# A change to a kernel

A Trainium2 kernel in raw Bass. Each change is traced through the code before it is run; then its result is given, and at the end why.

## The inputs

From the reference program:

~~~python
D_MODEL = 1024
BATCH = 1
SEQ = 512
DEPTH = 2
N_A_LAYERS = DEPTH // 2
N_B_LAYERS = DEPTH - N_A_LAYERS
PLE_DIM = 256
NORM_EPS = 1e-6
DN_HEADS = 8
DN_DK = 128
DN_DV = 128
DN_CONV = 4
DN_CHUNK = 64
DN_QK = DN_HEADS * DN_DK
DN_V = DN_HEADS * DN_DV
DN_IN = 2 * DN_QK + 2 * DN_V + 2 * DN_HEADS
DIL_CONFIGS = ((128, 1), (512, 4), (2048, 16))
N_ATT_GROUPS = len(DIL_CONFIGS)
HEAD_DIM = 128
Q_PER_GROUP = 4
KV_PER_GROUP = 2
Q_REP = Q_PER_GROUP // KV_PER_GROUP
ATT_BLOCK = 128
ALIBI_MAX = 8.0
Q_WIDTH = N_ATT_GROUPS * Q_PER_GROUP * HEAD_DIM
KV_WIDTH = N_ATT_GROUPS * 2 * KV_PER_GROUP * HEAD_DIM
ATT_OUT = Q_PER_GROUP * HEAD_DIM
MOE_GROUPS = 4
MOE_EXPERTS_PER_GROUP = 8
MOE_EXPERTS = MOE_GROUPS * MOE_EXPERTS_PER_GROUP
MOE_TOPK = 2
MOE_HIDDEN = 512
MOE_BLOCK = 128
kernel_name = 'yoco_deltanet_dilated_hmoe'
~~~

The reference program's inputs, by name, type and shape:

~~~text
x: float32 [1, 512, 1024]
p: float32 [2, 1, 512, 256]
a_norm: float32 [1, 1024]
a_w_in: float32 [1, 1024, 4112]
a_conv: float32 [1, 4, 3072]
a_A_log: float32 [1, 8]
a_dt_bias: float32 [1, 8]
a_o_norm: float32 [1, 128]
a_w_out: float32 [1, 1024, 1024]
kv_norm: float32 [1024]
w_kv: float32 [1024, 1536]
k_norm: float32 [3, 128]
b_norm: float32 [1, 1024]
b_w_q: float32 [1, 1024, 1536]
b_q_norm: float32 [1, 3, 128]
b_w_out: float32 [1, 512, 1024]
ffn_norm: float32 [2, 1024]
w_router_group: float32 [2, 1024, 4]
b_router_group: float32 [2, 4]
w_router_expert: float32 [2, 1024, 32]
b_router_expert: float32 [2, 32]
w1: float32 [2, 32, 1024, 512]
w3: float32 [2, 32, 1024, 512]
w2: float32 [2, 32, 512, 1024]
ple_norm: float32 [2, 1024]
w_ple_gate: float32 [2, 1024, 1024]
w_ple_proj: float32 [2, 256, 1024]
~~~

## The kernel

This version passes the check below. Parts that the changes do not touch are left out, as marked.

~~~python
from contextlib import ExitStack
import concourse.bass as bass
from concourse import mybir
import numpy as np
F32 = mybir.dt.float32
BF16 = mybir.dt.bfloat16
F32R = mybir.dt.float32r
I32 = mybir.dt.int32
ACT = mybir.ActivationFunctionType
ALU = mybir.AluOpType
AX = mybir.AxisListType
P = 128
D = 1024
SEQ = 512
NT = SEQ // P
DC = D // P
HALF = 512
EPS = 1e-6
PLE = 256
HEADS, DK = 8, 128
# ... lines 21 to 96 left out
def prefetch_experts(sp, k, layer, slots=range(RING)):
# ... lines 98 to 128 left out
def store_rows(sp, k, layer, tiles, settled):
    for t in tiles:
        sp.wait_ge(*settled[t])
        sp.dma_start(k.rows[layer][t * P:(t + 1) * P, :], k.H[:, t, :]).then_inc(k.s_rows, 16)
# ... lines 133 to 138 left out
def gate(k, layer, half):
# ... lines 140 to 146 left out
def norm_semaphores(k, tag):
    s = Net()
    (s.ss, s.var, s.std, s.rstd, s.turned, s.xnT, s.xnT_odd) = (
        k.sem(f"{tag}_{name}") for name in ("ss", "var", "std", "rstd", "turned", "xnT", "xnT_odd"))
# ... lines 151 to 155 left out
def norm_chunk(pe, s, c):
    pe.wait_ge(s.xnT_odd if c % 2 else s.xnT, c // 2 + 1)
def norm_scalar(act, k, s, gain, fresh=True, meanwhile=None, banks=DC):
# ... lines 159 to 162 left out
    for c in range(1, DC, 2):
        act.wait_ge(s.turned, c + 1)
        act.activation(k.xnT[:, c, :], k.bank[c % banks][:, :], ACT.Copy, scale=gain[:, c:c + 1]).then_inc(s.xnT_odd, 1)
def norm_scalar_rows(act, k, s, arrived=None, tiles=range(0, NT, 2)):
    for t in tiles:
        if arrived:
            act.wait_ge(*arrived[t])
        act.activation(k.xn[:, t, :], k.H[:, t, :], ACT.Square, accum_out=k.ss[:, t:t + 1]).then_inc(s.ss, 1)
    act.wait_ge(s.var, 1)
    act.activation(k.std[:, :], k.var[:, :], ACT.Sqrt).then_inc(s.std, 1)
    act.wait_ge(s.rstd, 1)
    for t in range(1, NT, 2):
        act.activation(k.xn[:, t, :], k.H[:, t, :], ACT.Copy, scale=k.rstd[:, t:t + 1]).then_inc(s.xn_odd, 1)
def load_sqrt_table(act, k):
    act.activation(k.scrap[:, :], k.eps, ACT.Sqrt)
def norm_vector(dve, k, s, gain, fresh=True, banks=DC):
    if fresh:
        norm_vector_rows(dve, k, s)
    for c in range(0, DC, 2):
        dve.wait_ge(s.turned, c + 1)
        dve.tensor_scalar(k.xnT[:, c, :], k.bank[c % banks][:, :], gain[:, c:c + 1], None,
                          ALU.mult).then_inc(s.xnT, 1)
def norm_vector_rows(dve, k, s, arrived=None, tiles=range(1, NT, 2)):
# ... lines 186 to 192 left out
    dve.tensor_scalar(k.var[:, :], k.ss[:, :], 1.0 / D, EPS, ALU.mult, ALU.add).then_inc(s.var, 1)
    dve.wait_ge(s.std, 1)
    dve.reciprocal(k.rstd[:, :], k.std[:, :]).then_inc(s.rstd, 1)
    dve.wait_ge(s.rstd, 1)
    for t in range(0, NT, 2):
        dve.tensor_scalar(k.xn[:, t, :], k.H[:, t, :], k.rstd[:, t:t + 1], None, ALU.mult).then_inc(s.xn, 1)
def squares_scalar(act, k, s, t, out):
    act.activation(out, k.H[:, t, :], ACT.Square, accum_out=k.ss[:, t:t + 1]).then_inc(s.ss, 1)
# ... lines 201 to 203 left out
def variance(dve, k, s, by_scalar, by_vector):
    dve.wait_ge(s.ss_odd, by_vector)
    dve.wait_ge(s.ss, by_scalar)
    dve.tensor_scalar(k.var[:, :], k.ss[:, :], 1.0 / D, EPS, ALU.mult, ALU.add).then_inc(s.var, 1)
# ... lines 208 to 210 left out
def inverse_deviation(dve, k, s):
    dve.wait_ge(s.std, 1)
    dve.reciprocal(k.rstd[:, :], k.std[:, :]).then_inc(s.rstd, 1)
def raw_chunk_scalar(act, k, s, c, gain, banks):
    act.wait_ge(s.turned, c + 1)
    act.activation(k.xnT[:, c, :], k.bank[c % banks][:, :], ACT.Copy, scale=gain[:, c:c + 1]).then_inc(s.xnT_odd, 1)
def raw_chunk_vector(dve, k, s, c, gain, banks):
    dve.wait_ge(s.turned, c + 1)
    dve.tensor_scalar(k.xnT[:, c, :], k.bank[c % banks][:, :], gain[:, c:c + 1], None, ALU.mult).then_inc(s.xnT, 1)
# ... lines 220 to 248 left out
ROW_CHUNK = DC - 1
# ... lines 250 to 253 left out
def input_scalar(act, k, g):
    for t in range(0, NT, 2):
        act.wait_ge(*g.x[t])
        act.activation(k.xn[:, t, :], k.H[:, t, :], ACT.Square, accum_out=k.ss[:, t:t + 1]).then_inc(g.ss, 1)
# ... lines 258 to 261 left out
    act.activation(k.xnT[:, ROW_CHUNK, :], k.bank[ROW_CHUNK][:, :], ACT.Copy,
                   scale=k.g_a[:, ROW_CHUNK:DC]).then_inc(g.raw, 1)
    act.wait_ge(g.spread, 1)
    act.activation(deviations_row(k), k.bank[ROW_CHUNK][:, :], ACT.Copy).then_inc(g.row, 1)
def input_vector(dve, k, g):
# ... lines 267 to 272 left out
    dve.tensor_scalar(k.var[:, :], k.ss[:, :], 1.0 / D, EPS, ALU.mult, ALU.add).then_inc(g.var, 1)
    dve.wait_ge(g.std, 1)
    dve.reciprocal(k.rstd[:, :], k.std[:, :]).then_inc(g.rstd, 1)
    dve.wait_ge(g.rstd, 1)
    dve.wait_ge(g.consts, 16)
    for t in range(NT):
        dve.tensor_scalar(diagonal(k)[:, t, :], k.ident, k.rstd[:, t:t + 1], None, ALU.mult).then_inc(g.diag, 1)
    dve.wait_ge(g.gain, 16)
    dve.wait_ge(g.row, 1)
    for c in range(ROW_CHUNK):
        dve.wait_ge(g.turned, c + 2)
        dve.scalar_tensor_tensor(k.xnT[:, c, :], k.bank[c][:, :], k.g_a[:, c:c + 1], deviations_row(k), ALU.mult,
                                 ALU.mult).then_inc(g.xnT, 1)
    dve.wait_ge(g.raw, 1)
    dve.tensor_tensor(k.xnT[:, ROW_CHUNK, :], k.xnT[:, ROW_CHUNK, :], deviations_row(k), ALU.mult).then_inc(g.xnT, 1)
# ... lines 288 to 297 left out
        last = pe.matmul(k.bank[ROW_CHUNK][:, t * P:(t + 1) * P], k.ones, diagonal(k)[:, t, :], start=True, stop=True)
    last.then_inc(g.spread, 1)
def input_chunk(pe, g, c):
    pe.wait_ge(g.xnT, c + 1)
# ... lines 302 to 309 left out
        last = pe.matmul(k.bank[2 + j][part_of(j), :], k.w_ab[:, c, :], k.xnT[:, c, :], start=(c < PARTS),
                         stop=(c >= DC - PARTS), skip_group_check=True)
# ... lines 312 to 317 left out
        last = pe.matmul(k.bank[2][:, t * 2 * HEADS:(t + 1) * 2 * HEADS], k.by_gate[:, t * P:(t + 1) * P], k.folded[:, :],
                         start=True, stop=True)
    last.then_inc(g.ab, 1)
def gates_pool(pool, k, g):
# ... lines 322 to 324 left out
    for j in range(1, PARTS):
        if j > 1:
            pool.wait_ge(g.folds, j - 1)
        pool.tensor_tensor(k.folded[:, :], first, k.ident[:, part_of(j)], ALU.add).then_inc(g.folds, 1)
# ... lines 329 to 334 left out
def gates_scalar(act, k, g):
# ... lines 336 to 347 left out
    act.activation(k.beta[:, :, :], ab[:, :, 0:HEADS], ACT.Exp, scale=-1.0).then_inc(g.eb, 1)
    act.activation(k.sp[:, :, :], k.sp[:, :, :], ACT.Exp, scale=-1.0).then_inc(g.es, 1)
# ... lines 350 to 414 left out
def invert_blocks(pool, k, s, g):
    part = slice(64 * g, 64 * (g + 1))
    L = k.Lb[part, :].rearrange("p (i j) -> p i j", i=BLOCK)
    T = k.Tb[part, :].rearrange("p (i j) -> p i j", i=BLOCK)
# ... lines 419 to 422 left out
    for j in range(BLOCK - 1):
        below = BLOCK - 1 - j
        step = k.step[part, 0:below * (j + 1)].rearrange("p (i c) -> p i c", i=below)
# ... lines 426 to 433 left out
def delta(k, loads, following):
# ... lines 435 to 438 left out
    bank = k.bank
# ... lines 440 to 445 left out
    def joined(a, l, t=None):
        a = a[:, 0:NT * P // 2] if t is None else a[:, t * P // 2:(t + 1) * P // 2]
        return a.rearrange("p (n b) -> p n b", b=1 << l)
    low, high = slice(0, P // 2), slice(P // 2, P)
    sides = ((slice(0, P), slice(0, P)), (low, high))
    with nc_block(k) as block:
        @block.tensor
        def _(pe):
            def queries_keys(h):
                pe.wait_ge(s.qk_landed[h % 2], 16 * (h // 2 + 1))
                w = load_half_head(k, h, 0)[0].rearrange("p (c j n) -> p c j n", c=DC, j=2)
                for j in range(2):
                    if h:
                        pe.wait_ge(s.conv, 2 * h - 1 + j)
                    for c in range(DC):
                        if h == 0 and j == 0:
                            input_chunk(pe, g, c)
                        m = pe.matmul(bank[j][:, :], w[:, c, j, :], k.xnT[:, c, :], start=(c == 0), stop=(c == DC - 1))
# ... lines 464 to 466 left out
            def values_gates(h):
                pe.wait_ge(s.vz_landed[h % 2], 16 * (h // 2 + 1))
                w = load_half_head(k, h, 1)[0].rearrange("p (c j n) -> p c j n", c=DC, j=2)
                for j in range(2):
# ... lines 471 to 474 left out
                    for c in range(DC):
                        m = pe.matmul(bank[j][:, :], w[:, c, j, :], k.xnT[:, c, :], start=(c == 0), stop=(c == DC - 1))
# ... lines 477 to 479 left out
            def unit(u, chunks):
                n, t = u // NT, u % NT
                for c in chunks:
                    w = k.w_out_late[c] if n else R.flat(0)[:, c * HALF:(c + 1) * HALF]
# ... lines 484 to 634 left out
        def _(dve):
            def conv(x, out, at, arrived, stepped, finished, taps=range(CONV)):
                which, h = at
                tap = lambda n: k.conv_w[:, which, h * CONV + n:h * CONV + n + 1]
                for n in taps:
# ... lines 640 to 644 left out
                    ins = dve.scalar_tensor_tensor(out[:, n:], x[:, 0:SEQ - n], tap(CONV - 1 - n), out[:, n:],
                                                   ALU.mult, ALU.add)
# ... lines 647 to 717 left out
            def remainder(h, t):
                dve.wait_ge(s.tok, 2 * h + 2)
                dve.wait_ge(s.kS, 3 * h + t)
                dve.scalar_tensor_tensor(k.vb[:, t, :], tile(bank[2], t), head_of(k.beG, h)[:, t:t + 1], k.vb[:, t, :],
                                         ALU.mult, ALU.add).then_inc(s.r, 1)
            def recur(h):
# ... lines 724 to 744 left out
                for t in range(NT - 1):
# ... lines 746 to 749 left out
                    else:
                        dve.wait_ge(s.St, 3 * h + t)
                        dve.scalar_tensor_tensor(new, old, head_of(k.eGlast, h)[:, t:t + 1], tile(bank[4], t),
                                                 ALU.mult, ALU.add).then_inc(s.St, 1)
# ... lines 754 to 774 left out
            for u in range(2 * NT):
                dve.wait_ge(done, u + 1)
                out = k.H[:, u % NT, u // NT * HALF:(u // NT + 1) * HALF]
                dve.tensor_tensor(out, out, bank[OUT_BANKS[u]][:, :], ALU.add).then_inc(added, 1)
        @block.scalar
        def _(act):
# ... lines 781 to 801 left out
            def keys(h):
# ... lines 803 to 805 left out
                for j in range(2):
                    act.wait_ge(s.ln, 2 * h + j + 1)
                    act.activation(k.rnorm[:, j, :], k.rnorm[:, j, :], ACT.Exp, scale=-0.5).then_inc(s.rn, 1)
                act.wait_ge(s.clip, 2 * h + 1)
                act.activation(k.L[:, h, :, :], k.L[:, h, :, :], ACT.Exp, scale=-1.0).then_inc(s.dec, 1)
# ... lines 811 to 821 left out
            def root(h):
                act.wait_ge(s.oss, h + 1)
                act.activation(k.rnorm[:, 2, :], bank[2][:, :], ACT.Ln, bias=k.eps[:, 0:1],
                               scale=1.0 / DK).then_inc(s.ln_o, 1)
                act.wait_ge(s.ln_o, h + 1)
                act.activation(k.rnorm[:, 2, :], k.rnorm[:, 2, :], ACT.Exp, scale=-0.5).then_inc(s.rn_o, 1)
# ... lines 828 to 859 left out
        def _(sp):
# ... lines 861 to 867 left out
            def export(h):
                sp.wait_ge(s.L, h + 1)
                out = k.L_blocks[h // GROUP].rearrange("(r h t) (i j) -> h r i t j", r=per, h=GROUP, i=BLOCK)
                for r in range(per):
                    rows = slice(r * BLOCK, (r + 1) * BLOCK)
# ... lines 873 to 876 left out
            def scatter(group):
                sp.wait_ge(s.flipped, group + 1)
                for which, src in ((0, k.Tb), (1, k.Lb)):
                    for r in range(per):
                        rows = slice(r * BLOCK, (r + 1) * BLOCK)
                        out = k.inverses[which, GROUP * group:GROUP * (group + 1), :, rows, rows].rearrange(
                            "h t i j -> (h t) i j")
                        at = 64 * group + 16 * r
                        sp.dma_start(out, src[at:at + 16, :].rearrange("p (i j) -> p i j", i=BLOCK)).then_inc(s.returned, 16)
# ... lines 886 to 893 left out
            def w_out_first():
                sp.wait_ge(s.proj_qk, 2 * HEADS)
                sp.dma_start(R.flat(0).rearrange("p (h n) -> p h n", h=HEADS),
                             k.w_out[:, :, 0:HALF]).then_inc(R.landed[0], 16)
            def w_out_late(heads):
                for h in heads:
                    sp.dma_start(k.w_out_late[h], k.w_out[:, h, HALF:]).then_inc(s.w_late, 16)
# ... lines 901 to 929 left out
ROWS = P // 4
NSCORE = 4 * P
NEAR_STEPS = P + 3 * ROWS
# ... lines 933 to 938 left out
def key_semaphores(k, tag):
    s = feature_semaphores(k, tag)
    (s.ss, s.ss_odd, s.var, s.std, s.rstd, s.xn, s.xn_odd, s.turned, s.xnT, s.xnT_odd, s.vproj, s.v, s.xh, s.xh_odd, s.xq) = (
        k.sem(f"{tag}_{name}") for name in
        ("ss", "ss_odd", "var", "std", "rstd", "xn", "xn_odd", "turned", "xnT", "xnT_odd", "vproj", "v", "xh", "xh_odd",
# ... lines 944 to 965 left out
def root_logarithm(act, k, s, n, bank):
# ... lines 967 to 969 left out
    act.activation(k.rnorm[:, n % 2, :], bank[:, :], ACT.Ln, bias=k.eps, scale=1.0 / HD).then_inc(s.ln, 1)
def root_power(act, k, s, n):
    act.wait_ge(s.ln, n + 1)
    act.activation(k.rnorm[:, n % 2, :], k.rnorm[:, n % 2, :], ACT.Exp, scale=-0.5).then_inc(s.rn, 1)
# ... lines 974 to 981 left out
        out, bank, rnorm = in_residues(out), residues(bank[:, :]), residues(rnorm)
    else:
        bank = bank[:, :]
    dve.scalar_tensor_tensor(out, bank, gain, rnorm, ALU.mult, ALU.mult).then_inc(s.out, 1)
class Keys:
# ... lines 987 to 993 left out
    def tensor(self, pe):
        k, s, bank = self.k, self.s, self.k.bank
# ... lines 996 to 1000 left out
        def project(j, tokens):
            w = self.weights(j // KVPG)[:, :, j % KVPG * HD:(j % KVPG + 1) * HD]
            for c in range(DC):
                last = pe.matmul(bank[(j + 2) % 4][:, tokens], w[:, c, :], k.xnT[:, c, tokens], start=(c == 0), stop=(c == DC - 1))
# ... lines 1005 to 1007 left out
        for j in range(KVPG):
            project(j, slice(0, AHEAD * P))
# ... lines 1010 to 1017 left out
        pe.wait_ge(s.xnT, 1)
        pe.wait_ge(s.xnT_odd, 1)
        for j in range(KVPG):
            project(j, slice(AHEAD * P, SEQ)).then_inc(s.proj, 1)
        sums(0)
        for j in range(KVPG, self.heads):
# ... lines 1024 to 1027 left out
            project(j, slice(0, SEQ)).then_inc(s.proj, 1)
            sums(j - 1)
        w = k.ring[:, 3:3 + GROUPS, :].rearrange("p g (c n) -> p g c n", c=DC)[:, :, :, KVPG * HD:]
        for n, (strided, d) in enumerate(self.units()):
# ... lines 1032 to 1036 left out
            for c in range(DC):
                if strided:
                    last = pe.matmul(bank[6 + n % 2][:, :], k.xnT[:, c, d::4], w[:, 1:, c, :], start=(c == 0),
                                     stop=(c == DC - 1))
                else:
                    last = pe.matmul(bank[6 + n % 2][:, 0:KVPG * HD], k.xnT[:, c, d * P:(d + 1) * P], w[:, 0, c, :],
# ... lines 1043 to 1046 left out
    def scalar(self, act):
        k, s, bank = self.k, self.s, self.k.bank
        act.wait_ge(*k.left.summed)
        act.activation(k.xn_last[:, HALF:], k.H[:, AHEAD, HALF:], ACT.Square, accum_out=k.ss[:, 0:1]).then_inc(s.ss, 1)
        act.wait_ge(s.var, 1)
        act.activation(k.std[:, AHEAD:NT], k.var[:, AHEAD:NT], ACT.Sqrt).then_inc(s.std, 1)
        act.wait_ge(s.rstd, 1)
        act.activation(k.xn_last[:, 0:HALF], k.H[:, AHEAD, 0:HALF], ACT.Copy, scale=k.rstd[:, AHEAD:NT]).then_inc(s.xn_odd, 1)
        act.wait_ge(s.turned, 2)
        for c in range(4):
            last = act.activation(k.xnT[:, 4 + c, AHEAD * P:], bank[7][:, c * P:(c + 1) * P], ACT.Copy,
                                  scale=k.g_kv[:, 4 + c:5 + c])
# ... lines 1059 to 1068 left out
        for c in range(DC):
            act.activation(k.xhT[:, c, :], k.xhT[:, c, :], ACT.Copy, scale=k.g_b[:, c:c + 1]).then_inc(s.xq, 1)
    def vector(self, dve):
        k, s, bank = self.k, self.s, self.k.bank
        dve.wait_ge(s.ss, 1)
        dve.tensor_tensor(k.ss[:, AHEAD:NT], k.ss[:, AHEAD:NT], k.ss[:, 0:1], ALU.add).then_inc(s.ss_odd, 1)
        dve.wait_ge(s.ss_odd, 1)
        dve.tensor_scalar(k.var[:, AHEAD:NT], k.ss[:, AHEAD:NT], 1.0 / D, EPS, ALU.mult, ALU.add).then_inc(s.var, 1)
        dve.wait_ge(s.std, 1)
        dve.reciprocal(k.rstd[:, AHEAD:NT], k.std[:, AHEAD:NT]).then_inc(s.rstd, 1)
        dve.wait_ge(s.rstd, 1)
        dve.tensor_scalar(k.xn_last[:, HALF:], k.H[:, AHEAD, HALF:], k.rstd[:, AHEAD:NT], None, ALU.mult).then_inc(s.xn, 1)
        dve.wait_ge(s.turned, 1)
        low = bank[6][:, :].rearrange("p (c n) -> p c n", c=4)
        dve.tensor_tensor(k.xnT[:, 0:4, AHEAD * P:], low, bcast(k.g_kv[:, 0:4], 2, P), ALU.mult).then_inc(s.xnT, 1)
# ... lines 1084 to 1089 left out
        for n, (strided, d) in enumerate(self.units()):
# ... lines 1091 to 1098 left out
def attention(k, preceding, load_out, following, block, past):
# ... lines 1100 to 1102 left out
    bank, R = k.bank, k.R
# ... lines 1104 to 1124 left out
    def _(pe):
# ... lines 1126 to 1147 left out
        def output(out, u, chunks, first, last):
            t, n = place(u)
            w = k.w_out_b
            for c in chunks:
                ins = pe.matmul(out[:, :], k.aoT[:, c, t * P:(t + 1) * P], w[:, c, n * HALF:(n + 1) * HALF],
# ... lines 1153 to 1155 left out
        def scores(b):
# ... lines 1157 to 1163 left out
            for g in (1, 2):
                for d in range(4):
                    at = n * P + d * ROWS
                    last = pe.matmul(out[d * ROWS:(d + 1) * ROWS, (g + 1) * P:(g + 2) * P], k.qT[:, g * QPG + qh, at:at + ROWS],
# ... lines 1168 to 1176 left out
        def combine(b):
            qh, n = blocks[b]
            head = qh // 2
            mine = slice(head * HD, (head + 1) * HD)
# ... lines 1181 to 1188 left out
            if n == NT - 1:
                for g in (1, 2):
                    for d in range(4):
                        at = (g - 1) * P + d * ROWS
                        last = pe.matmul(bank[OUT][:, d * P:(d + 1) * P], k.V[:, g, d, mine], k.PTb[:, :, at:at + ROWS], start=False,
# ... lines 1194 to 1244 left out
    def _(dve):
        def scaled(n):
            dve.wait_ge(q.rn, n + 1)
            for t in range(NT):
                tile = slice(t * P, (t + 1) * P)
# ... lines 1250 to 1252 left out
        def biased(b):
# ... lines 1254 to 1258 left out
            dve.scalar_tensor_tensor(sc[:, lo:2 * P], k.dist[:, lo:2 * P], -slope(0, qh), scores[:, lo:2 * P],
                                     ALU.mult, ALU.add)
            for g in (1, 2):
                here = slice((g + 1) * P, (g + 2) * P)
                at = 2 * P + (g - 1) * NEAR_STEPS + (NT - 1 - n) * ROWS
                last = dve.scalar_tensor_tensor(sc[:, here], k.dist[:, at:at + P], -slope(g, qh), scores[:, here],
                                                ALU.mult, ALU.add)
# ... lines 1266 to 1277 left out
        def add(out_bank, u, times):
            t, n = place(u)
            out = k.H[:, t, n * HALF:(n + 1) * HALF]
# ... lines 1281 to 1283 left out
            dve.tensor_tensor(out, out, out_bank[:, :], ALU.add).then_inc(s.added, 1)
        def add_early(u):
            add(bank[early_bank_of(u)], u, u + 1)
# ... lines 1287 to 1309 left out
        for u in range(2 * NT):
            add(bank[FINAL[u]], u, EARLY_UNITS + u + 1)
# ... lines 1312 to 1361 left out
def route_semaphores(k, layer):
    s = norm_semaphores(k, f"rt{layer}")
    (s.logits, s.gdiff, s.gexp, s.ediff, s.eexp, s.chosen, s.ranks, s.most, s.steps, s.places,
     s.parts, s.extra, s.sums, s.cleared, s.both, s.even, s.odd, s.product, s.kept, s.found) = (
        k.sem(f"rt{layer}_{name}") for name in
        ("logits", "gdiff", "gexp", "ediff", "eexp", "chosen", "ranks", "most", "steps", "places",
         "parts", "extra", "sums", "cleared", "both", "even", "odd", "product", "kept",
# ... lines 1369 to 1373 left out
        last = pe.matmul(out[:, :], memory.inputs[:, c, t * P:(t + 1) * P], memory.weights[:, c, :],
                         start=(c == 0), stop=(c == 1))
# ... lines 1376 to 1381 left out
def early_second(pe, k, s, layer):
    pe.wait_ge(k.s_p, 16 * 3 * (layer + 1))
    for t in range(EARLY_SECOND):
        from_p(pe, k, k.early_second_p, k.bank[early_bank(t)], t).then_inc(s.product, 1)
def first_half(pe, k, s, tiles):
    for t in tiles:
        if t == NT - 1:
            pe.wait_ge(s.kept, 1)
        from_p(pe, k, k.early_p, k.bank[product_bank(t)], t).then_inc(s.product, 1)
def keep_half(act, k, s, tiles):
    for t in tiles:
        act.wait_ge(s.product, EARLY_SECOND + t + 1)
        act.activation(k.product[:, t, :], k.bank[product_bank(t)][:, :], ACT.Copy).then_inc(s.kept, 1)
def keep_second(act, k, s):
    act.wait_ge(s.parts, 1)
    for t in range(EARLY_SECOND):
        act.wait_ge(s.product, t + 1)
        act.activation(k.y[:, t * HALF:(t + 1) * HALF], k.bank[early_bank(t)][:, :], ACT.Copy).then_inc(s.kept, 1)
def route_tensor(pe, k, s, layer, settled):
# ... lines 1401 to 1404 left out
    for c in range(DC):
        norm_chunk(pe, s, c)
        last = pe.matmul(k.bank[c % 2][c % 2 * ODD:c % 2 * ODD + LOGITS, :], k.w_router[:, layer, c, :], k.xnT[:, c, :],
# ... lines 1408 to 1426 left out
        last = pe.matmul(out, k.ones_b, k.M[:, u, :], start=(u == 0), stop=(u == NT - 1))
# ... lines 1428 to 1452 left out
def route_vector(dve, k, s, layer, settled):
# ... lines 1454 to 1457 left out
    for t in range(1, NT, 2):
# ... lines 1459 to 1461 left out
        squares_vector(dve, k, s, t, k.product[:, 2:4, :].rearrange("p t n -> p (t n)"))
# ... lines 1463 to 1467 left out
    dve.wait_ge(s.rstd, 1)
# ... lines 1469 to 1471 left out
    odd = slice(ODD, ODD + LOGITS)
# ... lines 1473 to 1475 left out
    for t in range(NT):
        dve.wait_ge(s.logits, t + 1)
        logits = dve.scalar_tensor_tensor(lg[:, t, :], k.bank[2 + t][:, 0:LOGITS], k.rstd[:, t:t + 1],
                                          k.b_router[:, layer, :], ALU.mult, ALU.add)
# ... lines 1480 to 1488 left out
    ch.link(dve.tensor_tensor(
        el[:, :, :].rearrange("p t (g e) -> p t g e", g=MG),
        lg[:, :, MG:].rearrange("p t (g e) -> p t g e", g=MG),
        bcast(k.gq[:, :, :], 3, ME), ALU.add))
# ... lines 1493 to 1497 left out
        last = dve.max_index(k.best_at[:, t, :], k.best[:, t, :], el[:, t, :])
# ... lines 1499 to 1502 left out
    ch.link(dve.tensor_copy(k.at[:, :, :], k.best_at[:, :, 0:2]))
    experts = bcast(k.iota[:, 0:EXPERTS], 1, NT)
    dve.tensor_tensor(k.oh1[:, :, :], experts, bcast(k.at[:, :, 0], 2, EXPERTS), ALU.is_equal).then_inc(s.found, 1)
    ch.link(dve.tensor_tensor(k.oh2[:, :, :], experts, bcast(k.at[:, :, 1], 2, EXPERTS), ALU.is_equal))
    dve.wait_ge(s.found, NT)
    dve.tensor_tensor(k.ed[:, :], k.best[:, :, 1], k.best[:, :, 0], ALU.subtract).then_inc(s.ediff, 1)
    dve.tensor_tensor(k.M[:, :, :], k.oh1[:, :, :], k.oh2[:, :, :], ALU.add).then_inc(s.chosen, 1)
# ... lines 1510 to 1513 left out
    ch.link(dve.tensor_tensor(k.rank[:, :, :], k.rank[:, :, :], raw, ALU.add))
def split_deviations(dve, k, ch):
    parts = k.aux[:, :, :, RSTD:PARTED]
    ch.link(dve.tensor_copy(parts[:, :, :, 0], bcast(k.rstd[:, :], 2, PAIRS)))
    ch.link(dve.tensor_tensor(k.gs[:, :], k.rstd[:, :], parts[:, :, 0, 0], ALU.subtract))
    ch.link(dve.tensor_copy(parts[:, :, :, 1], bcast(k.gs[:, :], 2, PAIRS)))
    ch.link(dve.tensor_tensor(parts[:, :, :, 2], bcast(k.gs[:, :], 2, PAIRS), parts[:, :, :, 1], ALU.subtract))
def route_pool(pool, k, s, layer, settled):
# ... lines 1522 to 1525 left out
    pool.tensor_tensor(k.both[:, :], k.ident[:, 0:LOGITS], k.ident[:, ODD:ODD + LOGITS], ALU.add).then_inc(s.both, 1)
def weigh_tokens(dve, k, s):
    ch = s.chain
    dve.wait_ge(s.gexp, 1)
    ch.link(dve.tensor_reduce(k.gs[:, :], k.ge[:, :, :], AX.X, ALU.add))
    dve.wait_ge(s.eexp, 1)
    ch.link(dve.scalar_tensor_tensor(k.gs[:, :], k.e2[:, :], 1.0, k.gs[:, :], ALU.add, ALU.mult))
    ch.link(dve.reciprocal(k.c1[:, :], k.gs[:, :]))
    ch.link(dve.tensor_tensor(k.c1[:, :], k.c1[:, :], k.rstd[:, :], ALU.mult))
# ... lines 1535 to 1537 left out
    ch.link(dve.tensor_tensor(k.Wt[:, :, :], k.oh1[:, :, :], k.oh2[:, :, :], ALU.add))
# ... lines 1539 to 1579 left out
        last = pe.matmul(k.bank[bank][:, 0:2], k.slot1h[:, t, :],
                         k.aux[:, t, bass.ds(pair, 1), PLACE:WEIGHT].rearrange("p q s -> p (q s)"),
                         start=(t == 0), stop=(t == NT - 1))
# ... lines 1583 to 1585 left out
        last = pe.matmul(k.bank[5][:, 0:PARTED - WEIGHT], k.slot1h[:, t, :],
                         k.aux[:, t, bass.ds(pair, 1), WEIGHT:PARTED].rearrange("p q s -> p (q s)"),
                         start=(t == 0), stop=(t == NT - 1))
    last.then_inc(s.weighed, 1)
def place_slots(dve, k, s, pair, i, alone=False, bank=4):
    dve.wait_ge(s.ids, i + 1)
    held = k.held[:, bass.ds(pair, 1)]
    dve.tensor_reduce(held, k.bank[bank][:, 0:2], AX.X, ALU.add).then_inc(s.held, 1)
# ... lines 1594 to 1596 left out
    dve.tensor_scalar(k.index[:, :], held, float(ABSENT), None, ALU.add).then_inc(s.index, 1)
def weigh_slots(dve, k, s, pair, i):
    dve.wait_ge(s.weighed, i + 1)
    dve.tensor_reduce(k.slot_rstd[:, bass.ds(pair, 1)], k.bank[5][:, RSTD - WEIGHT:PARTED - WEIGHT], AX.X, ALU.add)
    for e in range(2):
        half = slice(e * SLOTS, (e + 1) * SLOTS)
        last = dve.tensor_reduce(k.slot_weight[half, bass.ds(pair, 1)], k.bank[5][half, 3 * e:3 * e + 3], AX.X, ALU.add)
# ... lines 1604 to 1620 left out
        last = pe.transpose(k.bank[4 + half][:, c * P:(c + 1) * P], k.xg[:, 4 * half + c::DC], k.ident)
# ... lines 1622 to 1632 left out
def parts_of(k, n):
    return [part[:, n * HALF:(n + 1) * HALF] for part in (k.high, k.low)]
# ... lines 1635 to 1642 left out
        last = dve.tensor_scalar(k.Sb[:, t * P:(t + 1) * P], k.iota, k.held[:, bass.ds(pair, 1)], float(ABSENT - t * P),
                                 ALU.subtract, ALU.is_equal)
# ... lines 1645 to 1651 left out
def add_results(dve, k, s, i, js):
    for j in js:
        n, t = j // NT, j % NT
        dve.wait_ge(s.spread, 8 * i + j + 1)
        out = k.H[:, t, n * HALF:(n + 1) * HALF]
        dve.tensor_tensor(out, out, k.bank[6 + j % 2][:, :], ALU.add).then_inc(s.added, 1)
# ... lines 1658 to 1664 left out
def add_last(dve, k, s, js):
    for j in js:
        n, t = j // NT, j % NT
        dve.wait_ge(s.spread, j + 1)
        out = k.H[:, t, n * HALF:(n + 1) * HALF]
        dve.tensor_tensor(out, out, k.bank[last_bank(j)][:, :], ALU.add).then_inc(s.added, 1)
def spread_last(pe, k, s, marked):
    pe.wait_ge(*marked)
    for j in range(2 * NT):
# ... lines 1674 to 1678 left out
        for q, part in enumerate(parts_of(k, n)):
            last = pe.matmul(k.bank[last_bank(j)][:, :], k.Sb[:, t * P:(t + 1) * P], part, start=(q == 0), stop=(q == 1))
        last.then_inc(s.spread, 1)
def spread(pe, k, s, i, js, alone=False):
    for j in js:
# ... lines 1684 to 1689 left out
        for m, part in enumerate(parts_of(k, n)):
            last = pe.matmul(k.bank[6 + j % 2][:, :], k.Sb[:, t * P:(t + 1) * P], part, start=(m == 0), stop=(m == 1))
        last.then_inc(s.spread, 1)
def expert_up(pe, k, m, half, memory, out, done, arrived, each=None, apart=None):
# ... lines 1694 to 1696 left out
    for c in range(DC // 2):
        at = half * DC // 2 + c
        for e in range(2):
            rows = w[:, c, e, :] if apart is None or c < DC // 2 - 1 else apart[:, e * HALF:(e + 1) * HALF]
            last = pe.matmul(out[e * SLOTS:(e + 1) * SLOTS, :], k.xT[:, at, e * SLOTS:(e + 1) * SLOTS], rows,
                             start=(at == 0), stop=(at == DC - 1))
# ... lines 1703 to 1708 left out
        last = pe.transpose(k.bank[0][:, c * P:(c + 1) * P], k.h[:, c::FC], k.ident)
# ... lines 1710 to 1724 left out
def down_product(pe, k, piece, c, n, apart=None):
    w = quarter(piece, c % 2 * 2 + n).rearrange("p (e n) -> p e n", e=2)
    if apart is not None:
        w = apart[:, :, n, :]
    for e in range(2):
        last = pe.matmul(k.bank[2 + n][e * SLOTS:(e + 1) * SLOTS, :], k.hT[:, c, e * SLOTS:(e + 1) * SLOTS], w[:, e, :],
                         start=(c == 0), stop=(c == FC - 1), skip_group_check=True)
    return last
LAST_ORDER = ((2, 0), (3, 0), (2, 1), (3, 1))
def last_pieces_arrived(pe, k, s, layer):
    landed = landed_counts(k, layer)
    for m in (4, 5):
# ... lines 1737 to 1739 left out
        for at in range(QUARTERS - 1):
            if m == 5:
                pe.wait_ge(s.last_landed[at], 16)
def expert_down_last(pe, k, s, last_s, layer):
# ... lines 1744 to 1755 left out
    for at, (c, n) in enumerate(LAST_ORDER):
        if at < QUARTERS - 1:
            pe.wait_ge(s.last_landed[at], 16)
        else:
            arrived(5)
        last = down_product(pe, k, slot_memory(k, 5), c, n)
        if c == FC - 1:
            last.then_inc(last_s.yps, 1)
def activate_hidden(act, k, s, i, pair, alone=False):
# ... lines 1765 to 1767 left out
    act.activation(k.h[:, :], k.bank[0][:, :], ACT.Silu, scale=k.slot_rstd[:, bass.ds(pair, 1)]).then_inc(s.silu, 1)
    act.wait_ge(s.hidden_turned, i + 1)
    act.activation(k.hT[:, :, :], k.bank[0][:, :].rearrange("p (c n) -> p c n", c=FC), ACT.Copy).then_inc(s.hT, 1)
def scale_results(act, k, s, i, alone=False):
# ... lines 1772 to 1775 left out
    for n in range(2):
        act.wait_ge(s.yps, 2 * i + n + 1)
        act.activation(parts_of(k, n)[0], k.bank[2 + n][:, :], ACT.Copy, scale=k.weight_now[:, 0:1]).then_inc(s.high, 1)
def scale_last(act, k, s, last):
# ... lines 1780 to 1782 left out
    for n in range(2):
        act.wait_ge(last.yps, n + 1)
        act.activation(parts_of(k, n)[0], k.bank[2 + n][:, :], ACT.Copy, scale=k.weight_now[:, 0:1]).then_inc(last.high, 1)
# ... lines 1786 to 1822 left out
        expert_up(pe, k, 1, 1, memory, k.bank[1], s.h3, arrived, apart=k.early_quarter if first else None)
# ... lines 1824 to 1842 left out
    identify_tokens(pe, k, s, 1, 1, bank=SECOND_IDS)
# ... lines 1844 to 1849 left out
    pair(turns, 0, last=True)
# ... lines 1851 to 1880 left out
    place_slots(dve, k, s, 1, 1, bank=SECOND_IDS)
# ... lines 1882 to 1893 left out
def experts_fetch(pool, k, s, r, layer):
    pool.wait_ge(k.s_rows, 16 * NT * (layer + 1))
    pool.wait_ge(r.product, EARLY_SECOND)
# ... lines 1897 to 1902 left out
def experts_loads(sp, k, s, r, layer):
# ... lines 1904 to 1914 left out
    def load_last(m, src):
        if m == PIECES - 1:
# ... lines 1917 to 1919 left out
            for at, (c, n) in enumerate(LAST_ORDER):
                which = c % 2 * 2 + n
                sp.dma_start(quarter(slot_memory(k, slot), which), quarter(src, which)).then_inc(
                    s.last_landed[at] if at < QUARTERS - 1 else landed[slot], 16)
    def load_of(j, q, pieces=range(PIECES)):
        def load(m, src):
# ... lines 1926 to 1929 left out
            if j is not None and n >= SLOTS_IN_RING:
                sem, count = ended(s, n - SLOTS_IN_RING)
                sp.wait_ge(sem, j * (TURN * (2 if sem is s.yps else 1)) + count)
            elif j is not None:
                sem, count = ended(s, TURN * PIECES + n - SLOTS_IN_RING)
                sp.wait_ge(sem, (j - 1) * (TURN * (2 if sem is s.yps else 1)) + count)
# ... lines 1936 to 1938 left out
            if j is None and n - SLOTS_IN_RING in SHARED:
# ... lines 1940 to 2010 left out
def embed_semaphores(k, layer):
    s = norm_semaphores(k, f"pe{layer}")
    (s.gate, s.sig, s.prod, s.sum, s.p, s.gates) = (
        k.sem(f"pe{layer}_{name}") for name in ("gate", "sig", "prod", "sum", "p", "gates"))
# ... lines 2015 to 2022 left out
def turn_ahead(pe, k, a, chunks):
# ... lines 2024 to 2026 left out
    for c in chunks:
        if c >= 4:
            pe.wait_ge(a.xnT_odd if c % 2 else a.xnT, c // 2 - 1)
# ... lines 2030 to 2032 left out
def ahead_scalar(act, k, s, a, j):
    t = j // 2
    if j % 2 and t < AHEAD:
        if t == AHEAD - 1:
            load_sqrt_table(act, k)
        act.wait_ge(s.sum, j + 1)
        act.activation(rows_ahead(k, t), k.H[:, t, :], ACT.Square, accum_out=k.ss[:, t:t + 1]).then_inc(a.ss, 1)
        if t == AHEAD - 1:
            act.wait_ge(a.var, 1)
            act.activation(k.std[:, 0:AHEAD], k.var[:, 0:AHEAD], ACT.Sqrt).then_inc(a.std, 1)
            act.wait_ge(a.rstd, 1)
            act.activation(rows_ahead(k, 1), k.H[:, 1, :], ACT.Copy, scale=k.rstd[:, 1:2]).then_inc(a.xn_odd, 1)
            act.activation(k.scrap[:, :], k.eps, ACT.Sigmoid)
    if j == 2 * AHEAD:
        act.wait_ge(s.sum, j + 1)
        act.activation(k.product[:, 0, :], k.H[:, AHEAD, 0:HALF], ACT.Square, accum_out=k.ss[:, AHEAD:NT]).then_inc(a.ss, 1)
        for c in range(1, DC, 2):
            act.wait_ge(a.turned, c + 1)
            act.activation(k.xhT[:, c, 0:AHEAD * P], k.bank[2 + c % 4][:, 0:AHEAD * P], ACT.Copy).then_inc(a.xnT_odd, 1)
            act.wait_ge(a.xnT_odd, c // 2 + 1)
            last = act.activation(k.xnT[:, c, 0:AHEAD * P], k.xhT[:, c, 0:AHEAD * P], ACT.Copy, scale=k.g_kv[:, c:c + 1])
        last.then_inc(a.keys, 1)
def ahead_vector(dve, k, s, a, j):
    if j == 2 * AHEAD - 1:
        dve.wait_ge(a.ss, AHEAD)
        dve.tensor_scalar(k.var[:, 0:AHEAD], k.ss[:, 0:AHEAD], 1.0 / D, EPS, ALU.mult, ALU.add).then_inc(a.var, 1)
        dve.wait_ge(a.std, 1)
        dve.reciprocal(k.rstd[:, 0:AHEAD], k.std[:, 0:AHEAD]).then_inc(a.rstd, 1)
        dve.wait_ge(a.rstd, 1)
        for t in range(0, AHEAD, 2):
            dve.tensor_scalar(rows_ahead(k, t), k.H[:, t, :], k.rstd[:, t:t + 1], None, ALU.mult).then_inc(a.xn, 1)
    if j == 2 * AHEAD:
        for c in range(0, DC, 2):
            dve.wait_ge(a.turned, c + 1)
            dve.tensor_copy(k.xhT[:, c, 0:AHEAD * P], k.bank[2 + c % 4][:, 0:AHEAD * P]).then_inc(a.xnT, 1)
# ... lines 2068 to 2073 stand in the diff
    for j in range(2 * NT):
        t, n = j // 2, j % 2
        if j == 0:
            pe.wait_ge(s.gates, 16)
            norm_chunk(pe, s, DC - 4)
        elif j == 1:
            R.arrived(pe, GATE)
# ... lines 2081 to 2086 stand in the diff
            if a and j == 2 * NT - 1 and c == DC // 2:
                turn_ahead(pe, k, a, range(DC // 2, DC))
            last = pe.matmul(k.bank[j % 2][:, :], k.xnT[:, c, t * P:(t + 1) * P], w[:, c, :],
                             start=(c == 0), stop=(c == DC - 1))
        last.then_inc(s.gate, 1)
        if a and j == 2 * AHEAD:
            turn_ahead(pe, k, a, range(DC // 2))
    R.taken(GATE, s.gate, 2 * NT)
def embed_scalar(act, k, s, a, layer):
    for c in range(1, DC, 2):
        raw_chunk_scalar(act, k, s, c, k.g_ple[:, layer, :], 4)
    act.wait_ge(s.rstd, 1)
    for j in range(2 * NT):
# ... lines 2100 to 2105 stand in the diff
            ahead_scalar(act, k, s, a, j)
    if layer == 0:
        load_sqrt_table(act, k)
def embed_vector(dve, k, s, r, a, layer):
    for c in range(0, DC, 2):
        raw_chunk_vector(dve, k, s, c, k.g_ple[:, layer, :], 4)
    dve.wait_ge(r.kept, NT + EARLY_SECOND)
    for j in range(2 * NT):
        t, n = j // 2, j % 2
# ... lines 2115 to 2120 stand in the diff
        dve.tensor_tensor(out, out, k.sg[:, j % 2, :], ALU.add).then_inc(s.sum, 1)
        if a:
            ahead_vector(dve, k, s, a, j)
def feed_forward(k, layer, following, block, before):
    r = route_semaphores(k, layer)
    s = expert_semaphores(k, f"mx{layer}")
    m = more_semaphores(k, layer)
    last = last_semaphores(k, layer)
    R = k.R
    e = embed_semaphores(k, layer)
    a = norm_semaphores(k, "ahead") if layer == 0 else None
    if a:
        row_semaphores(k, a, "ahead")
        a.keys = k.sem("ahead_keys")
    s.frees = (s.half0, s.h1, s.half2, s.h3, s.half4, s.yps)
    settled = [(last.added, NT + t + 1) for t in range(NT)]
    by_scalar, by_vector = (0, 1, 2), (3,)
    @block.tensor
    def _(pe):
        route_tensor(pe, k, r, layer, before)
# ... lines 2141 to 2188 left out
        route_pool(pool, k, r, layer, before)
        experts_fetch(pool, k, s, r, layer)
        more_experts(pool, k, m, r, layer, lambda n, i, pair: fetch_rows(pool, k, s, layer, i, alone=True))
    @block.sync
    def _(sp):
        def more(slot, src):
            sp.dma_start(slot_memory(k, slot), src).then_inc(m.landed, 16)
        experts_loads(sp, k, s, r, layer)
        sp.wait_ge(*ended(s, PAIRS * PIECES - 7))
        for dst, src in embedded(k, layer):
            sp.dma_start(dst, src).then_inc(e.p, 16)
        sp.wait_ge(*ended(s, PAIRS * PIECES - 8))
        sp.dma_start(*gate(k, layer, 0)).then_inc(e.gates, 16)
        sp.wait_ge(*ended(s, (PAIRS - 1) * PIECES + GATE))
        sp.dma_start(*gate(k, layer, 1)).then_inc(k.R.landed[GATE], 16)
        def load_more(n, i, pair):
            sp.wait_ge(s.yps, 2 * i)
            load_expert_pair(k, layer, pair, more)
        more_experts(sp, k, m, r, layer, load_more,
                     first=lambda: sp.wait_ge(*s.gate_landed),
                     then=lambda: sp.dma_start(*gate(k, layer, 1)).then_inc(m.reloaded, 16))
# ... lines 2210 to 2219 stand in the diff
        k.left.gated, k.left.keys = (e.gate, 2 * NT), (a.keys, 2)
def nc_block(k):
    return k.nc.Block()
def host_distances():
    row = np.arange(P)
    d, j = row // ROWS, row % ROWS
    back = P + (4 * j + d)[:, None] - np.arange(2 * P)[None, :]
    parts = [np.where((back >= 0) & (back <= WINDOW), back, BIG)]
    steps = j[:, None] + (P - ROWS) - np.arange(NEAR_STEPS)[None, :]
    for every in (1, 4):
        parts.append(np.where((steps >= 0) & (steps % every == 0), 4.0 * steps, BIG))
    return np.concatenate(parts, axis=1).astype(np.float32)
CONSTS = (("ident", P), ("ones", P), ("iota", P), ("first", EXPERTS), ("eps", 1), ("place", 2 * NT))
TRIANGLES = (("before", P), ("upto", P))
def host_constants():
    i = np.arange(P)
    t = {
        "ident": np.eye(P),
        "ones": np.ones((P, P)),
        "before": (i[:, None] < i[None, :]),
        "upto": (i[:, None] <= i[None, :]),
# ... lines 2241 to 2252 left out
def build(nc, t, out):
    with ExitStack() as ctx:
# ... lines 2255 to 2266 left out
        k.bank = [ctx.enter_context(nc.psum_tensor(f"bank{i}", [P, HALF], F32)) for i in range(8)]
        k.w1, k.w3, k.w2, k.w_heads, k.p_t = (t[name] for name in ("w1", "w3", "w2", "w_heads", "p_t"))
        k.w_gate, k.w_proj = t["w_ple_gate"], t["w_ple_proj"]
        k.out_t = out[0].rearrange("(t p) d -> p t d", p=P)
        k.ring = sb("ring", [P, RING, 4096])
        k.H = sb("H", [P, NT, D])
# ... lines 2273 to 2276 left out
        k.late_p.weights, k.late_p.inputs = (
            k.ring3[:, 1, at:at + 1024].rearrange("p (c n) -> p c n", c=2) for at in (0, 1024))
        k.xnT = k.ring2[:, 0, :].rearrange("p (c n) -> p c n", c=DC)
        k.xn = k.ring2[:, 1, :].rearrange("p (t d) -> p t d", t=NT)
        k.xhT = k.ring2[:, 1, :].rearrange("p (c n) -> p c n", c=DC)
        k.rows = [nc.dram_tensor(f"rows{layer}", (SEQ, D), F32, kind="Internal").ap() for layer in range(2)]
        k.consts = sb("consts", [P, sum(n for _, n in CONSTS)])
# ... lines 2284 to 2297 left out
        (k.ss, k.var, k.std, k.rstd) = (
            sb(name, [P, NT]) for name in
            ("ss", "var", "std", "rstd"))
# ... lines 2301 to 2303 left out
        k.s_out = k.sem("stored")
# ... lines 2305 to 2319 left out
        with phase():
# ... lines 2321 to 2332 left out
            k.y = sb("y", [P, D])
# ... lines 2334 to 2338 left out
            k.best, k.at = (best[:, at:at + NT * n].rearrange("p (t n) -> p t n", t=NT) for at, n in ((0, 8), (64, 2)))
            k.best_at = sb("best_at", [P, NT, 8], mybir.dt.uint32)
            k.lg, k.gd, k.gq, k.ge = (
                k.y[:, at:at + NT * n].rearrange("p (t e) -> p t e", t=NT)
                for at, n in ((HALF, MG + EXPERTS), (HALF + 256, MG), (HALF + 320, MG), (HALF + 384, MG)))
            k.product = sb("product", [P, NT, HALF])
            k.by_expert, k.both = k.product[:, 0, :], k.product[:, 1, 0:LOGITS]
            sb("below", [P, 64])
            k.xg = sb("xg", [P, D])
            k.sg = sb("sg", [P, 2, HALF])
            k.h, k.hT = k.sg[:, 0, :], k.sg[:, 1, :].rearrange("p (c n) -> p c n", c=FC)
            k.xT = sb("xT", [P, DC, 2 * SLOTS])
            with phase():
                k.early_quarter = sb("early_quarter", [P, 2 * HALF])
                k.early_piece = sb("early_piece", [P, 2, 2, HALF])
            k.Sb, _ = sb("Sb", [P, SEQ], F32R), sb("between", [P, SEQ])
            k.high, k.low = (sb(name, [P, D], F32R) for name in ("high", "low"))
# ... lines 2356 to 2359 left out
            k.early_p.weights = k.sg[:, :, :]
        with phase():
            spare = sb("spare", [P, 2 * HALF])
# ... lines 2363 to 2395 left out
            def loads(sp, g, weights):
                x = t["x"][0].rearrange("(t p) d -> p t d", p=P)
                for n in range(NT):
                    sp.dma_start(k.H[:, n, :], x[:, n, :]).then_inc(*g.x[n])
# ... lines 2400 to 2420 left out
            (k.T, k.V) = (shared[:, at:at + 1024].rearrange("p (b t n) -> p b t n", b=2, t=NT) for at in (5632, 6656))
            k.zeros = k.T[:, 0, :, :].rearrange("p t n -> p (t n)")
            k.w_out_late = ([spare[:, n * HALF:(n + 1) * HALF] for n in range(2)]
                            + [a[:, n * HALF:(n + 1) * HALF] for a in (k.Lb, k.Tb) for n in range(2)]
# ... lines 2425 to 2428 left out
            part = lambda at, n: by_head[:, at * SEQ:(at + n) * SEQ]
            four = lambda a: a.rearrange("p (t n) -> p t n", t=NT)
            k.qk = part(0, 4).rearrange("p (b j n) -> p b j n", b=2, j=2)
            k.sqr = part(4, 2).rearrange("p (j n) -> p j n", j=2)
            k.cv = by_head[:, 6 * SEQ:9 * SEQ].rearrange("p (j n) -> p j n", j=3)
            k.dif, k.glogB = (four(part(at, 1)) for at in (9, 10))
            k.eGrow = k.rnorm[:, 2, :]
            k.C = part(4, 2).rearrange("p (l t n) -> p l t n", l=JOINS, t=NT)
            k.kd, k.vb, k.us = (four(part(at, 1)) for at in (10, 1, 2))
            k.X = part(0, 1)[:, 0:NT * P // 2]
            k.osq, k.og = (part(at, 1) for at in (6, 7))
# ... lines 2440 to 2457 left out
        def group(w, slot, g):
            return (k.R.flat(slot).rearrange("p (c n) -> p c n", c=DC),
                    w.rearrange("(p c) n -> p c n", c=DC)[:, :, g * HALF:(g + 1) * HALF])
# ... lines 2461 to 2516 left out
def kernel(**inputs):
# ... lines 2518 to 2524 left out
    for name in ("w1", "w3", "w2"):
        by_quarter = data[name].reshape(2, PAIRS, 2, P, 2, QUARTERS, HALF)
# ... lines 2527 to 2534 left out
    for what in ("w", "b"):
        data[f"{what}_router"] = _np.concatenate(
            [_np.asarray(inputs[f"{what}_router_{part}"]) for part in ("group", "expert")], axis=-1)
# ... lines 2538 to 2546 left out
    out = nc.dram_tensor("out_0", (1, SEQ, D), F32, kind="ExternalOutput").ap()
# ... lines 2548 to 2550 left out
~~~

## The check

Each version is built for the chip and then run in the instruction-level simulator with its race detector on. The run must end, and the outputs must be finite and agree with the reference within bounds. A version can fail by a data race, a semaphore race, a deadlock, NaN or inf, wrong values, a read of memory that it has not written, or a refusal by the build. The simulator fills memory that was never written with NaN and refuses most reads of bytes that still belong to an earlier tile.

## Change 1, to the kernel above

~~~diff
--- before.py
+++ after.py
@@ -2068,6 +2068,8 @@
             dve.wait_ge(a.xnT, c // 2 + 1)
             last = dve.tensor_scalar(k.xnT[:, c, 0:AHEAD * P], k.xhT[:, c, 0:AHEAD * P], k.g_kv[:, c:c + 1], None, ALU.mult)
         last.then_inc(a.keys, 1)
+def final_columns(part):
+    return slice(part * HALF // 2, (part + 1) * HALF // 2)
 def embed_tensor(pe, k, s, a):
     R = k.R
     turn_residual(pe, k, s, 4)
@@ -2081,6 +2083,14 @@
         else:
             pe.wait_ge(s.prod, j - 1)
         w = (k.ring3[:, 0, :], R.flat(GATE))[n].rearrange("p (c n) -> p c n", c=DC)
+        if a is None and j == 2 * NT - 1:
+            for part in range(2):
+                at = final_columns(part)
+                for c in range(DC):
+                    last = pe.matmul(k.bank[1][:, at], k.xnT[:, c, t * P:(t + 1) * P], w[:, c, at],
+                                     start=(c == 0), stop=(c == DC - 1))
+                last.then_inc(s.gate, 1)
+            break
         for c in range(DC):
             if j == 0:
                 norm_chunk(pe, s, c)
@@ -2100,6 +2110,12 @@
         act.wait_ge(s.gate, j + 1)
         if j >= 2:
             act.wait_ge(s.sum, j - 1)
+        if a is None and j == 2 * NT - 1:
+            for part in range(2):
+                act.wait_ge(s.gate, j + 1 + part)
+                act.activation(k.sg[:, 1, final_columns(part)], k.bank[1][:, final_columns(part)], ACT.Sigmoid,
+                               scale=k.rstd[:, NT - 1:NT]).then_inc(s.sig, 1)
+            break
         act.activation(k.sg[:, j % 2, :], k.bank[j % 2][:, :], ACT.Sigmoid,
                        scale=k.rstd[:, j // 2:j // 2 + 1]).then_inc(s.sig, 1)
         if a:
@@ -2115,6 +2131,15 @@
         dve.wait_ge(s.sig, j + 1)
         early = k.y[:, t * HALF:(t + 1) * HALF] if t < EARLY_SECOND else None
         product = k.product[:, t, :] if n == 0 else k.bank[4 + t][:, :] if early is None else early
+        if a is None and j == 2 * NT - 1:
+            for part in range(2):
+                at = final_columns(part)
+                dve.wait_ge(s.sig, j + 1 + part)
+                dve.tensor_tensor(k.sg[:, 1, at], k.sg[:, 1, at], product[:, at], ALU.mult).then_inc(s.prod, 1)
+                dve.wait_ge(s.prod, j + 1 + part)
+                out = k.H[:, t, HALF + part * HALF // 2:HALF + (part + 1) * HALF // 2]
+                dve.tensor_tensor(out, out, k.sg[:, 1, at], ALU.add).then_inc(s.sum, 1)
+            break
         dve.tensor_tensor(k.sg[:, j % 2, :], k.sg[:, j % 2, :], product, ALU.mult).then_inc(s.prod, 1)
         dve.wait_ge(s.prod, j + 1)
         out = k.H[:, t, n * HALF:(n + 1) * HALF]
@@ -2210,10 +2235,13 @@
         if following:
             following(sp)
         else:
-            for t in range(NT):
+            for t in range(NT - 1):
                 sp.wait_ge(e.sum, 2 * (t + 1))
                 sp.dma_start(k.out_t[:, t, :], k.H[:, t, :]).then_inc(k.s_out, 16)
-            sp.wait_ge(k.s_out, 16 * NT)
+            for n, at in enumerate((slice(0, HALF), slice(HALF, HALF + HALF // 2), slice(HALF + HALF // 2, D))):
+                sp.wait_ge(e.sum, 2 * (NT - 1) + n + 1)
+                sp.dma_start(k.out_t[:, NT - 1, at], k.H[:, NT - 1, at]).then_inc(k.s_out, 16)
+            sp.wait_ge(k.s_out, 16 * (NT - 1) + 16 * 3)
     if layer == 0:
         k.left = Net()
         k.left.summed, k.left.active = (e.sum, 2 * NT), (e.sig, 2 * NT)
~~~

### Trace

1. The diff, hunk by hunk.
- New helper `final_columns(part)`: slice 0:256 for part 0, 256:512 for part 1.
- `embed_tensor`: with `a is None` and j = 7, two runs of 8 matmuls into `k.bank[1][:, at]`, `s.gate` incremented after each, then `break`.
- `embed_scalar`: at j = 7, two Sigmoids from `k.bank[1]` to `k.sg[:, 1, ...]`, on `s.gate` 8 and 9, each raising `s.sig`.
- `embed_vector`: at j = 7, two multiply and add pairs, on `s.sig`, `s.prod` and `s.sum`.
- Sync queue: tiles 0 to 2 stored whole, tile 3 in three pieces; final wait 16 * 3 + 48.

2. When the branch is live. `a = norm_semaphores(...) if layer == 0 else None`, so only layer 1 takes it. NT = 4, so j = 7 gives t = 3, n = 1. Trips j = 0 to 6 are unchanged: at j = 0 the product goes to bank 0 and `s.gate` becomes 1; at j = 3 it goes to bank 1 and `s.gate` becomes 4; at j = 6 bank 0 and 7.

3. Semaphore totals. After the split, `s.gate` gets 7 + 2 = 9. Scalar waits for 8 (`j + 1`), then `j + 1 + part` = 8 and 9. `s.sig` reaches 8 then 9; Vector waits for 8 and 9. `s.prod` goes 8, 9 and is waited at 8, 9; `s.sum` ends at 9. Each value has a producer ahead of it, and each semaphore has one producing engine. `R.taken(GATE, s.gate, 2 * NT)` still records 8, although reads of that slot now end at 9. In layer 1 the sync queue's else branch shows no later load into the slot, only the stores. No printed consumer is harmed. No hang found.

4. Could part 0 overwrite bank 1 before trip 5's contents are consumed? Tensor waits `s.prod` >= j - 1 = 6. The sixth product follows `s.sig` 6, which the Sigmoid of j = 5 raises when it has read bank 1. This closes the old reader of bank 1.

5. Accumulation. Part 0 has `start=(c == 0)` and `stop=(c == DC - 1)` over 8 chunks, columns 0 to 255. Part 1 starts a new group on columns 256 to 511. The Trainium skill's PSUM page says a first matmul clears the written-bits over the whole 2 KiB bank but leaves the data. Part 0's group has ended by then, since matmuls complete in program order, so its sums stand. Values would be right in both halves.

6. What does Scalar do while part 1 is computed? Tensor issues:
`last.then_inc(s.gate, 1)` after part 0 (gate = 8), and goes straight on with `pe.matmul(k.bank[1][:, at], ...)` for columns 256:512. No wait stands between the parts.
Scalar, at gate 8 and sum 6, issues
`act.activation(k.sg[:, 1, final_columns(part)], k.bank[1][:, final_columns(part)], ACT.Sigmoid, ...)` reading bytes 0 to 1023 of each partition in bank 1.
Tensor writes bytes 1024 to 2047 of the same bank on the same 128 partitions. The bytes are disjoint, the bank and all four quadrants are shared.

7. Is anything ordering those two accesses? The Scalar read is after part 0 through gate 8. Part 1's writes are after part 0 only through the Tensor queue. Tensor's last wait was `s.prod` >= 6, older than the read. Nothing makes part 1 wait for `s.sig` 8, and nothing makes the part 0 read wait for gate 9. The pair is unordered.

8. Could Scalar's other wait, `act.wait_ge(s.sum, j - 1)`, delay the read past part 1? It asks for sum >= 6, the end of trip 5. Tensor was already past `s.prod` 6 before starting part 0, and the sixth addition directly follows that product on Vector. The Sigmoid of j = 6 can finish during part 0's eight matmuls of 256 columns or soon after. So the read probably starts while part 1's eight matmuls are running, although timing does not decide whether it is ordered.

9. Does bank sharing matter when columns differ? The skill's PSUM page states that any two engines on one bank and quadrant at once collide, disjoint columns included, with an error and mostly wrong read data. It asks for guards per bank, not per address. The printed kernel gives each tile's logits a bank of its own, `k.bank[2 + t][:, 0:LOGITS]`, and alternates `bank[j % 2]` here, so before the change the reader and the writer were in different banks.

10. Part 1 on Scalar waits gate 9, after the last Tensor write. That read is ordered. Vector reads `product`, for t = 3 either bank 7 or `k.y` depending on `EARLY_SECOND`, whose constant is left out. Neither is bank 1, and the `r.kept` wait precedes the loop.

11. Is `k.sg[:, 1, :]` free? Its last use was j = 5; Scalar holds sum >= 6, which is after that addition. Scalar's part 1 write touches columns 256:512 while Vector works on columns 0:256. SBUF bytes are disjoint and SBUF has no such bank rule. Vector's second product waits sig 9, and each addition waits its own product, so the same-engine read after write is covered.

12. Stores. Sum 7 covers tile 3 columns 0:512, sum 8 covers 512:768, sum 9 covers 768:1024. `out` in Vector is `HALF + part * 256` onward, matching. Six DMAs give 96 and the wait is 48 + 48 = 96. For tile 2, `2 * (t + 1)` = 6. Complete and in step.

13. Operands. Matmul widths of 256 fit one bank, `w[:, c, at]` keeps unit step, and the multiply has at most one PSUM input. Nothing here for the build to refuse.

14. Weighing. Counts, values and stores hold. The one fault is the Scalar read of bank 1 columns 0:256 against the Tensor writes of columns 256:512, with no semaphore between them. It should be met at the last trip of layer 1's embedding, as a PSUM bank conflict. The remaining doubt is whether the detector judges by bank or by byte; with a byte rule the version would pass.

Verdict before the run: it fails with a data race (chance of passing: 21 in 100).

### Result

The version failed with a data race.

~~~text
PsumBankConflict: PSUM bank conflict (core 0): Activation READ(bank1) and the earlier PE WRITE(bank1) both use PSUM bank 1, partitions 0-31, and nothing orders them: the earlier instruction is PE instruction #4510 and engine Activation is only synchronized with PE instructions through #4502.
Prior Instruction I-9910 :  PE Matmult out=[dt.float32@bank1_set+256:[[512, 128], [1, 256]]] in=[dt.float32@ring_1_set+3840:[[24576, 128], [1, 256]], dt.float32@ring2_3_set+3968:[[8192, 128], [1, 128]]] start_tensor_calc=False stop_tensor_calc=True tile_size=(128, 128) tile_position=(0, 0)  update:S[pe1_gate]++1
Current Instruction I-10683 : ACT Activation wait:S[pe1_gate]>=8 out=[dt.float32@sg_45_set+512:[[1024, 128], [1, 256]]] in=[dt.float32@bank1_set:[[512, 128], [1, 256]], 0, dt.float32@rstd_19_set+3:[[4, 128], [1, 1]], 0] func=ActivationFunctionType.Sigmoid  update:S[pe1_sig]++1
~~~

## Trying a fix

Steps 6 to 9 found it: the Sigmoid on `pe1_gate` >= 8 knows Tensor only through #4502, part 0's last matmul; #4510 closes part 1, columns 256 onward of bank 1. Part 1 needs its own bank: bank 2, emptied before trip 0 finishes, needs no new wait.

~~~diff
--- before.py
+++ after.py
@@ -2088,5 +2088,5 @@
                 at = final_columns(part)
                 for c in range(DC):
-                    last = pe.matmul(k.bank[1][:, at], k.xnT[:, c, t * P:(t + 1) * P], w[:, c, at],
+                    last = pe.matmul(k.bank[1 + part][:, at], k.xnT[:, c, t * P:(t + 1) * P], w[:, c, at],
                                      start=(c == 0), stop=(c == DC - 1))
                 last.then_inc(s.gate, 1)
@@ -2114,5 +2114,5 @@
             for part in range(2):
                 act.wait_ge(s.gate, j + 1 + part)
-                act.activation(k.sg[:, 1, final_columns(part)], k.bank[1][:, final_columns(part)], ACT.Sigmoid,
+                act.activation(k.sg[:, 1, final_columns(part)], k.bank[1 + part][:, final_columns(part)], ACT.Sigmoid,
                                scale=k.rstd[:, NT - 1:NT]).then_inc(s.sig, 1)
             break
~~~

The first Sigmoid reads bank 1 while Tensor writes bank 2; the second waits for gate 9. Bank 2's last printed reader is `raw_chunk_vector` at c = 6, and trip 0's `norm_chunk` waits for its fourth `s.xnT`. Products lie in banks 4 upward or SBUF. No count changes. The risks are a left-out use of bank 2 and a fault in the stores that the conflict hid; both look small. Chance of passing: 92 in 100.

The patched version passed the check.

The run confirms that the patched version passes the check; it was not run on a chip. The patch cures the fault: part 1 is written to bank 2 while the first Sigmoid reads bank 1. It adds no wait and keeps both halves, the overlap and the stores, at the price of a third bank for the gate matmuls. By reading alone, bank 0 would also serve, but only if Tensor first waited for the Sigmoid of trip 6 to have read it, by `s.sig` 7 or the later `s.prod` 7.

## Why change 1 failed

The Trainium skill's PSUM page gives the rule: two engines at once on one bank and quadrant collide, whichever bytes they use. Before the change, `k.bank[j % 2]` put consecutive trips in different banks, and `pe.wait_ge(s.prod, j - 1)` held a trip until its bank's previous reader was done. The split kept that wait but put two results in one bank. On a chip an overlap raises `PSUM_COLLISION` and mostly corrupts the read; how often they overlap is not run.

The trace in hindsight. The verdict was right. Steps 6, 7 and 9 decided it, and they hold. The result settles the doubt in step 14: for two engines in PSUM the detector judges by bank and partitions, not by byte. Step 8's overlap timing stays an estimate, not run. Step 10 rested in part on the left-out `EARLY_SECOND`, but either value avoids bank 1, and bank 2 as well. The recount agrees: gate, sig, prod and sum each end at 9, and six stores of 16 give 96. The patched version keeps these counts.

To carry over. When one PSUM result is split so that its first part is read while the matmuls of the second still run, check that the parts lie in different banks or quadrants, or that a wait orders them; disjoint columns are not enough.
